# A change to a kernel

A Trainium2 kernel in raw Bass. Each change is traced through the code before it is run; then its result is given, and at the end why.

## The inputs

From the reference program:

~~~python
D_MODEL = 1024
BATCH = 1
SEQ = 1024
DEPTH = 2
DEC_BATCH = 8
DEC_SEQ = 1
PAST_LEN = 256
PAGE_SIZE = 128
N_MIXERS = 2
N_A_LAYERS = (DEPTH + 1) // 2
N_B_LAYERS = DEPTH // 2
WINDOWS = (128, 512, 2048)
DILATIONS = (1, 4, 16)
N_GROUPS = 3
A_HEADS = 8
A_HEAD_DIM = 64
A_BLOCK = 128
R_HEADS = 4
R_QK_DIM = D_MODEL // R_HEADS
R_V_DIM = 2 * R_QK_DIM
R_CHUNK = 128
FFN_HIDDEN = ((8 * D_MODEL + 3 * 256 - 1) // (3 * 256)) * 256
ROPE_THETA = 10000.0
EPS = 1e-6
kernel_name = "dilated_window_retention_hybrid_step"
_drawn_inputs = setup_inputs
def setup_inputs(seed: int = 0) -> dict:
    key = jax.random.key(seed)
    ks = jax.random.split(key, 24)
    f32 = jnp.float32
    def nrm(k, shape, scale):
        return scale * jax.random.normal(k, shape, f32)
    a_width = A_HEADS * A_HEAD_DIM
    r_in = R_HEADS * (2 * R_QK_DIM + 2 * R_V_DIM)
    return {
        "x_prompt": nrm(ks[0], (BATCH, SEQ, D_MODEL), 1.0),
        "x_sample": nrm(ks[1], (DEC_BATCH, DEC_SEQ, D_MODEL), 1.0),
        "cache_kv_g0": nrm(ks[2], (N_A_LAYERS, DEC_BATCH, min(WINDOWS[0], PAST_LEN), 2, A_HEADS, A_HEAD_DIM), 1.0),
        "cache_kv_g1": nrm(ks[3], (N_A_LAYERS, DEC_BATCH, min(WINDOWS[1], PAST_LEN), 2, A_HEADS, A_HEAD_DIM), 1.0),
        "cache_kv_g2": nrm(ks[4], (N_A_LAYERS, DEC_BATCH, min(WINDOWS[2], PAST_LEN), 2, A_HEADS, A_HEAD_DIM), 1.0),
        "state_retention": nrm(ks[5], (N_B_LAYERS, DEC_BATCH, R_HEADS, R_QK_DIM, R_V_DIM), 1.0),
        "mix_norm": 1.0 + nrm(ks[6], (DEPTH, D_MODEL), 0.1),
        "ffn_norm": 1.0 + nrm(ks[7], (DEPTH, D_MODEL), 0.1),
        "a_w_qkv": nrm(ks[8], (N_A_LAYERS, D_MODEL, N_GROUPS * 3 * a_width), D_MODEL ** -0.5),
        "a_q_norm": 1.0 + nrm(ks[9], (N_A_LAYERS, N_GROUPS, A_HEAD_DIM), 0.1),
        "a_k_norm": 1.0 + nrm(ks[10], (N_A_LAYERS, N_GROUPS, A_HEAD_DIM), 0.1),
        "a_w_o": nrm(ks[11], (N_A_LAYERS, a_width, D_MODEL), a_width ** -0.5),
        "r_w_in": nrm(ks[12], (N_B_LAYERS, D_MODEL, r_in), D_MODEL ** -0.5),
        "r_out_norm": 1.0 + nrm(ks[13], (N_B_LAYERS, R_HEADS, R_V_DIM), 0.1),
        "r_w_o": nrm(ks[14], (N_B_LAYERS, R_HEADS * R_V_DIM, D_MODEL), (R_HEADS * R_V_DIM) ** -0.5),
        "f_w_gate": nrm(ks[15], (DEPTH, D_MODEL, FFN_HIDDEN), D_MODEL ** -0.5),
        "f_w_up": nrm(ks[16], (DEPTH, D_MODEL, FFN_HIDDEN), D_MODEL ** -0.5),
        "f_w_down": nrm(ks[17], (DEPTH, FFN_HIDDEN, D_MODEL), FFN_HIDDEN ** -0.5),
    }
def setup_inputs(seed=0):
    import zlib
    import numpy as np
    out = dict(_drawn_inputs(seed))
    spreads = {}
    factors = {'a_q_norm': 2.956}
    for name, (base, spread) in spreads.items():
        noise = np.random.default_rng([zlib.crc32(name.encode()), seed]).standard_normal(out[name].shape)
        drawn = base * np.exp(spread * noise) if base else spread * noise
        out[name] = __import__('jax').numpy.asarray(drawn.astype(out[name].dtype))
    for name, factor in factors.items():
        out[name] = (out[name] * factor).astype(out[name].dtype)
    return out
~~~

## The kernel

This version passes the check below. Parts that the changes do not touch are left out, as marked.

~~~python
from contextlib import ExitStack
import concourse.bass as bass
from concourse import mybir
F32 = mybir.dt.float32
F32R = mybir.dt.float32r
ALU = mybir.AluOpType
ACT = mybir.ActivationFunctionType
AX = mybir.AxisListType
P = 128
D = 1024
KC = D // P
NS, NP = 8, 1024
# ... lines 13 to 18 left out
G, H, DH = 3, 8, 64
AW = H * DH
RH, RQ, RV = 4, 256, 512
# ... lines 22 to 25 left out
SLOTS = 3
CS = 3
# ... lines 28 to 42 left out
AU = G * NP // P
# ... lines 44 to 47 left out
AT_PIECES = [2 if a // 8 == 2 else 1 for a in range(AU)]
# ... lines 49 to 51 left out
TURN_ORDER = (1, 2, 0, 3)
# ... lines 53 to 61 left out
def residues(a):
    return a >= 16
def key_columns(a):
    if residues(a):
        return slice(P, P + DH)
    return slice(0 if AT_PREV[a] else P, 2 * P)
# ... lines 68 to 76 left out
    return sum(tile_stores(x) for x in range(b, n, QB))
# ... lines 78 to 84 left out
def trunk(nc, x, w, c, kv_cache, state_in, y, kv_p, kv_s, ret_p, ret_s, scratch):
    qkv_dram, acc_dram, q_dram, k_dram, v_dram, g_dram = scratch
    ctx = ExitStack()
    def sb(name, shape, dt=F32, scope=None):
        return (scope or ctx).enter_context(nc.sbuf_tensor(name, shape, dt))
    def sem(name):
        return ctx.enter_context(nc.semaphore(name))
# ... lines 92 to 116 left out
    ss = sb("ss", [P, 2, H], scope=top)
    rq = sb("rq", [P, 2, H], scope=top)
    ri = sb("ri", [P, 2, H], scope=top)
    qn = sb("qn", [P, H, DH], scope=top)
    qc = sb("qc", [P, H, DH], scope=top)
    qs = sb("qs", [P, H, DH], scope=top)
# ... lines 123 to 154 left out
    bS = sb("bS", [P, 2, NS, H], scope=A)
    bl = sb("bl", [NS * H, 4], scope=A)
    B = ExitStack()
    bK = sb("bK", [P, 2, 2, AW], scope=B)
    bQ = sb("bQ", [P, 2, 2, AW], scope=B)
    B2 = ExitStack()
    maskD = sb("maskD", [P, DH], scope=B2)
    aq = sb("aq", [P, 4, P], scope=B2)
    ak = sb("ak", [P, 2, 4, P], scope=B2)
    sc = sb("sc", [P, 2, H, 2 * P], scope=B2)
    pt = sb("pt", [P, H, 2, P], scope=B2)
    al = sb("al", [P, 2, H, DH + 2], scope=B2)
    sb("pad_attention", [P, 524], scope=B2)
    qkv = sb("qkv", [P, QS, 3, AW], scope=B2)
    maskP = sb("maskP", [P, 2 * P], scope=B2)
    B2.close()
    B2 = ExitStack()
    cb = sb("cb", [P, CS, G, H, DH + 2], scope=B2)
    cw = sb("cw", [P, 2, G, H], scope=B2)
    cm = sb("cm", [P, 4, H], scope=B2)
    cp = sb("cp", [P, AW], scope=B2)
    bV = sb("bV", [P, NS, 2, AW], scope=B2)
    B2.close()
    B.close()
    B = ExitStack()
    bP = sb("bP", [NS * H, 2 * P], scope=B)
    bM = sb("bM", [P, NS, NS * H], scope=B)
    bT = sb("bT", [P, 2, NS, NS * H], scope=B)
# ... lines 183 to 219 left out
    ps = ctx.enter_context(nc.psum_tensor("ps", [P, 8, 512], F32))
# ... lines 221 to 228 left out
    table_loaded = sem("table_loaded")
# ... lines 230 to 237 left out
    hid_hi, hid_ready = sem("hid_hi"), sem("hid_ready")
    rrope_step, rrope_done = sem("rrope_step"), sem("rrope_done")
    v_ready, silu_done = sem("v_ready"), sem("silu_done")
    turned_scaled, gate_ready = sem("turned_scaled"), sem("gate_ready")
    rstored = [sem(f"rstored{b}") for b in range(RW)]
    aqk_loaded = [sem(f"aqk_loaded{b}") for b in range(QS)]
    av_loaded = [sem(f"av_loaded{b}") for b in range(QS)]
    q_turned, k_turned, aq_ready, ak_ready = (sem(n) for n in ("q_turned", "k_turned", "aq_ready", "ak_ready"))
    s_done, s_masked, m_ready, p_ready = sem("s_done"), sem("s_masked"), sem("m_ready"), sem("p_ready")
    p_turned, pt_ready, pt_ready2, pv_done, acc_ready = (sem(n) for n in ("p_turned", "pt_ready", "pt_ready2", "pv_done", "acc_ready"))
    acc_stored = [sem(f"acc_stored{b}") for b in range(2)]
    cb_loaded = [sem(f"cb_loaded{b}") for b in range(CS)]
    c_max, c_step, cm_done, cw_exp, co_ready, co_turned, o_hi, o_lo = (sem(n) for n in ("c_max", "c_step", "cm_done", "cw_exp", "co_ready", "co_turned", "o_hi", "o_lo"))
    b_loaded = [sem(f"b_loaded{b}") for b in range(2)]
    b_prod, b_red = sem("b_prod"), sem("b_red")
    bv_loaded = [sem(f"bv_loaded{b}") for b in range(NS // 2)]
    b_scored, b_turned, b_step, b_exp, b_pturned, b_masked, b_pv, b_diag, b_out = (
        sem(n) for n in ("b_scored", "b_turned", "b_step", "b_exp", "b_pturned", "b_masked", "b_pv",
                         "b_diag", "b_out"))
    r_loaded = [sem(f"r_loaded{b}") for b in range(RS)]
    k_up, kd_ready, rs_done, sT_ready, qd_ready, ro_done, up_done, st_ready = (
        sem(n) for n in ("k_up", "kd_ready", "rs_done", "sT_ready", "qd_ready", "ro_done", "up_done", "st_ready"))
    rsq_half, rsq_added = sem("rsq_half"), sem("rsq_added")
    rsq_ready, rsum_done, rroot_ready, rstep, y_ready, y_hi, y_lo = (
        sem(n) for n in ("rsq_ready", "rsum_done", "rroot_ready", "rstep", "y_ready", "y_hi", "y_lo"))
# ... lines 263 to 267 left out
        sem(n) for n in ("zl_step", "zr_ready", "zo_ready", "zo_turned", "zy_step", "zy_hi", "zy_lo"))
# ... lines 269 to 285 left out
    def tok(t):
        return slice(t * TS, (t + 1) * TS)
# ... lines 288 to 291 left out
    with nc.Block() as block:
        @block.gpsimd
        def _(pool):
# ... lines 295 to 302 left out
            def square_sums(n):
                for x in range(TG):
                    for k in range(1, KC):
# ... lines 306 to 308 left out
                        if k == 1:
                            pool.tensor_tensor(out, sq[:, (a - 1) % 4, :], sq[:, a % 4, :], ALU.add).then_inc(sq_used, 2)
                        else:
                            pool.wait_ge(sq_used, a)
                            pool.tensor_tensor(out, out, sq[:, a % 4, :], ALU.add).then_inc(sq_used, 1)
# ... lines 314 to 318 left out
            for u in range(3, U_WO + SLOTS):
                pp, part = (u - SLOTS) // 2, (u - SLOTS) % 2
                pool.wait_ge(lo_ready[u % SLOTS], u // SLOTS)
                pool.wait_ge(job_done, 2 * MT * pp + tile_done(M_ORDER.index(0)) - 3 * (1 - part))
# ... lines 323 to 349 left out
            with pool.Fori(0, RH) as h:
                load(h, 0, first)
                load(h, 1, first)
                for ch in range(8):
                    pool.wait_ge(rsq_ready, h * 8 + (ch + 1))
                    pool.tensor_tensor(rsq[:, 0:2, :], rsq[:, 0:2, :], rsq[:, 2:4, :], ALU.add).then_inc(rsq_half, 1)
                    pool.wait_ge(rsq_half, h * 8 + (ch + 1))
                    pool.tensor_tensor(rsq[:, 0, :], rsq[:, 0, :], rsq[:, 1, :], ALU.add).then_inc(rsq_added, 1)
# ... lines 358 to 363 left out
        def _(sp):
# ... lines 365 to 368 left out
            for dst, src in ((small[:, :], c["small"]), (ident[:, :], c["ident"]),
                             (ropeC[:, :, :], c["ropeC"]), (ropeS[:, :, :], c["ropeS"]), (qkg[:, :, :], c["qkg"])):
                sp.dma_start(dst, src).then_inc(const_loaded, 16)
            sp.dma_start(xT[:, :, tok(2)], x[:, :, tok(2)]).then_inc(x_loaded[2], 16)
            for r, m in enumerate(M_ORDER):
                if r >= 3:
                    sp.wait_ge(row_sum, r - 2)
                for part in ([slice(32 * j, 32 * j + 32) for j in range(4)] if m == 0 else [slice(0, P)]):
                    rows = slice(0, 32) if m == 0 else slice(tile_columns(m), tile_columns(m) + P)
                    sp.dma_start(xr[part, r % 3, :], c["x_rows"][rows, :]).then_inc(xr_loaded[r % 3], 16)
            def pieces(src, a):
                g, i = a // 8, a % 8
                if g == 0:
                    return [(slice(0, P), src[i * P:(i + 1) * P, :])]
                if g == 1:
                    return [(slice(0, P), src.rearrange("(l r) n -> r l n", r=4)[i // 2, i % 2 * P:(i % 2 + 1) * P, :])]
                by_residue = src.rearrange("(l r) n -> r l n", r=16)
                return [(slice(q * 64, (q + 1) * 64), by_residue[2 * i + q, :, :]) for q in range(2)]
            def at_load(a, tensors, loaded):
                for s in tensors:
                    for part, src in pieces(qkv_dram[a // 8, s, NS:T, :], a):
                        sp.dma_start(qkv[part, unit_slot(a), s, :], src).then_inc(loaded[a % QS], 16)
            qk_tiles = 0
            for n in range(TILES):
                pp, m, b = n // MT, M_ORDER[n % MT], n % QB
                if n == TILES - MT:
# ... lines 395 to 399 left out
                    sp.dma_start(maskP[:, :], c["maskP"]).then_inc(table_loaded, 16)
# ... lines 401 to 405 left out
                dst = qkv_dram[pp // 3, pp % 3, :, :]
                if m == 0:
                    for j in range(4):
                        sp.dma_start(dst[0:NS, j * P:(j + 1) * P], ot[32 * j:32 * j + NS, b, 0:P]).then_inc(stored[b], 16)
                else:
                    sp.dma_start(dst[tile_columns(m):tile_columns(m) + P, :], ot[:, b, :]).then_inc(stored[b], 16)
            sp.wait_ge(job_done, J_WO)
            sp.wait_ge(rope_done, G * 2 * MT)
            sp.dma_start(maskD[:, :], c["maskD"]).then_inc(table_loaded, 16)
            def cache_rows(b, s):
                cols = slice(s * AW, (s + 1) * AW)
                return ((slice(0, P), 0, kv_cache[0][b, :, cols]),
                        (slice(0, 64), 1, kv_cache[1][b, :, cols].rearrange("(l r) n -> l r n", r=4)[:, 0, :]),
                        (slice(64, 80), 1, kv_cache[2][b, :, cols].rearrange("(l r) n -> l r n", r=16)[:, 0, :]),
                        (slice(80, 83), 1, qkv_dram[:, 1 + s, b, :]))
            def sample_load(b):
                if b >= 2:
                    sp.wait_ge(b_scored, b - 1)
                for part, tl, src in cache_rows(b, 0):
                    sp.dma_start(bK[part, b % 2, tl, :], src).then_inc(b_loaded[b % 2], 16)
                for part, tl, g in ((slice(0, P), 0, 0), (slice(0, 64), 1, 1), (slice(64, 80), 1, 2)):
                    n = part.stop - part.start
                    sp.dma_start(bQ[part, b % 2, tl, :], qkv_dram[g, 0, b, :].partition_broadcast(n)).then_inc(b_loaded[b % 2], 16)
                sp.dma_start(bQ[80:83, b % 2, 1, :], qkv_dram[:, 0, b, :]).then_inc(b_loaded[b % 2], 16)
            for a in range(2, QS):
                at_load(a, (0, 1), aqk_loaded)
                at_load(a, (2,), av_loaded)
            for b in range(QB):
                sp.wait_ge(stored[b], 16 * (stores_to(TILES, b) + 1))
            sample_load(0)
            sample_load(1)
            for a in range(AU):
                sp.wait_ge(acc_ready, a + 1)
                for part, dst in pieces(acc_dram[a // 8], a):
                    sp.dma_start(dst, al[part, a % 2, :, :].rearrange("p h n -> p (h n)")).then_inc(acc_stored[a % 2], 16)
                if 1 <= a and a + QS - 1 < AU:
                    at_load(a + QS - 1, (2,), av_loaded)
                if a + QS < AU:
                    at_load(a + QS, (0, 1), aqk_loaded)
                if 2 <= a + 1 < NS:
                    sample_load(a + 1)
                if a == NS + 2:
                    sp.wait_ge(b_scored, NS)
                    sp.dma_start(bM[:, :, :], c["blockmask"]).then_inc(table_loaded, 16)
                    sp.dma_start(bD[:, :], c["diagmask"]).then_inc(table_loaded, 16)
                    sp.dma_start(bE[:, :, :], c["select"]).then_inc(table_loaded, 16)
            for k in range(2):
                sp.wait_ge(acc_stored[k], 16 + 16 * sum(AT_PIECES[k::2]))
            def cb_load(m):
                rows = slice(C_ORDER[m] * P, (C_ORDER[m] + 1) * P)
                sp.dma_start(cb[:, m % CS, :, :, :].rearrange("p g h n -> p g (h n)"),
                             acc_dram[:, rows, :].rearrange("g p n -> p g n")).then_inc(cb_loaded[m % CS], 16)
            def bv_load(b):
                for part, tl, src in cache_rows(b, 1):
                    sp.dma_start(bV[part, b, tl, :], src).then_inc(bv_loaded[b // 2], 16)
# ... lines 461 to 478 left out
            sp.dma_start(cosR[:, :], c["cosR"]).then_inc(table_loaded, 16)
            sp.dma_start(sinR[:, :], c["sinR"]).then_inc(table_loaded, 16)
            sp.dma_start(ron[:, :, :], c["ron"]).then_inc(table_loaded, 16)
            def r1_stores(h):
                n = 0
                for dst in (q_dram, k_dram):
                    for t in T_ORDER:
                        sp.wait_ge(rrope_done, h * (2 * TG) + (n + 2))
                        sp.sem_inc(sp_gate, 1)
                        sp.dma_start(dst[bass.ds(h, 1), :, :, tok(t)].rearrange("a p f t -> (a p) f t"),
# ... lines 489 to 541 left out
            def chunk_loads(h, first=False):
# ... lines 543 to 545 left out
                if first:
                    sp.dma_start(eye[:, :, :, :], c["eye"]).then_inc(table_loaded, 16)
                    sp.dma_start(gsel[:, :], c["gsel"]).then_inc(table_loaded, 16)
# ... lines 549 to 592 left out
        def _(act):
# ... lines 594 to 599 left out
            def norm(n, x):
                t = T_ORDER[x] if n else x
                for k in range(KC):
                    if n or k == 0:
                        x_final(act, n, x, k)
                    act.activation(hH[:, k, tok(t)], xT[:, k, tok(t)], ACT.Copy, scale=gains[:, n, k:k + 1]).then_inc(h_hi, 1)
# ... lines 606 to 610 left out
            def root(n, x):
                act.wait_ge(sum_done, sum_index(n, x) + 1)
                act.activation(rt[:, T_ORDER[x], :], ps[:, sum_bank(n, x), 0:TS], ACT.Sqrt, bias=epsb, scale=1.0 / D).then_inc(root_ready, 1)
            def row_squares(r):
                act.wait_ge(xr_loaded[r % 3], 16 * (r // 3 + 1 + 3 * (r % 3 == M_ORDER.index(0))))
                act.activation(xr[:, r % 3, :], xr[:, r % 3, :], ACT.Square, accum_out=tokn[:, 3, M_ORDER[r]:M_ORDER[r] + 1]).then_inc(row_sum, 1)
# ... lines 617 to 619 left out
            for k in range(KC):
# ... lines 621 to 630 left out
                act.activation(hH[:, k, tok(0)], xT[:, k, tok(0)], ACT.Copy, scale=gains[:, 0, k:k + 1]).then_inc(h_hi, 1)
# ... lines 632 to 638 left out
            for n in range(TILES):
# ... lines 640 to 646 left out
                heads = 2 if m == 0 else H
                act.wait_ge(job_done, tile_done(n))
                if pp % 3 < 2:
                    k = qk_tiles % 2
                    for h in range(heads):
                        act.activation(junk[:, h * DH:(h + 1) * DH], ps[:, b, h * DH:(h + 1) * DH], ACT.Square,
                                       accum_out=ss[:, k, h:h + 1]).then_inc(head_sq, 1)
# ... lines 654 to 659 left out
                    if pp % 3 == 0:
                        act.activation(rq[:, k, 0:heads], ss[:, k, 0:heads], ACT.Sqrt, bias=tokn[:, 1, m:m + 1], scale=1.0).then_inc(root_q, 1)
                    else:
                        act.activation(rq[:, k, 0:heads], ss[:, k, 0:heads], ACT.Sqrt, bias=tokn[:, 0, m:m + 1], scale=1.0 / DH).then_inc(root_q, 1)
                    qk_tiles += 1
                else:
# ... lines 666 to 668 left out
                    act.activation(ot[:, n % QB, 0:heads * DH], ps[:, b, 0:heads * DH], ACT.Copy, scale=tokn[:, 2, m:m + 1]).then_inc(drained[b], 1)
                if n == MT - 1:
                    act.activation(tokn[:, 3, :], tokn[:, 0, :], ACT.Sqrt, scale=1.0 / EPS).then_inc(tok_root, 1)
# ... lines 672 to 674 left out
                act.sem_inc(drained[b], G * QKV_J // NB - len(range(b, TILES, NB)))
            def queries(f):
                act.wait_ge(q_turned, f + 1)
                if f:
                    act.wait_ge(s_done, 2 * f)
                act.activation(aq[:, :, :], ps[:, 0, :].rearrange("p (c t) -> p c t", c=4), ACT.Copy).then_inc(aq_ready, 1)
            def exps(f, xs):
                for x in xs:
                    w_ = sc[:, f % 2, x, key_columns(f)]
                    act.activation(w_, w_, ACT.Exp, bias=al[:, f % 2, x, DH:DH + 1],
                                   accum_out=al[:, f % 2, x, DH + 1:DH + 2]).then_inc(p_ready, 1)
            def turned_odd(a, n):
                q = TURN_ORDER[n]
                act.wait_ge(p_turned, 4 * a + n + 1)
                src = ps[:, 7, :].rearrange("p (x h t) -> p x h t", x=2, h=2)
                if AT_PREV[a]:
                    act.activation(pt[:, 2 * q:2 * q + 2, :, :], src, ACT.Copy).then_inc(pt_ready2, 1)
                else:
                    w = DH if residues(a) else P
                    act.activation(pt[:, 2 * q:2 * q + 2, 1, 0:w], src[:, :, 1, 0:w], ACT.Copy).then_inc(pt_ready2, 1)
            act.wait_ge(table_loaded, 16)
            def exps_half(a, half):
                act.wait_ge(m_ready, 2 * a + half + 1)
                exps(a, EXP_ORDER[4 * half:4 * half + 4])
            queries(0)
            queries(1)
            exps_half(0, 0)
            exps_half(0, 1)
            for a in range(AU):
                turned_odd(a, 1)
                turned_odd(a, 3)
                if a + 2 < AU:
                    queries(a + 2)
                if a + 1 < AU:
# ... lines 709 to 711 left out
            act.activation(bP[:, 0:211], bP[:, 0:211], ACT.Exp, bias=bl[:, 0:1], accum_out=bl[:, 1:2]).then_inc(b_exp, 1)
            cut_hi(U_WO + 2, J_WO)
            def tile_exp(m):
                act.wait_ge(c_max, 3 * m + 3)
                act.activation(cw[:, m % 2, :, :], cw[:, m % 2, :, :], ACT.Exp).then_inc(cw_exp, 1)
            tile_exp(0)
            for m in range(NP // P):
                act.wait_ge(c_step, 4 * m + 4)
                for hh in range(H):
                    part = cb[:, m % CS, 2, hh, 0:DH]
                    mult = act.activation(part, part, ACT.Copy, scale=cw[:, m % 2, 2, hh:hh + 1])
# ... lines 723 to 725 left out
                if m:
                    act.wait_ge(co_turned, m)
                    cols = slice(NS + C_ORDER[m - 1] * P, NS + (C_ORDER[m - 1] + 1) * P)
                    act.activation(oH[:, :, cols], ps[:, 6, :].rearrange("p (c t) -> p c t", c=4), ACT.Copy).then_inc(o_hi, 1)
            act.wait_ge(co_turned, NP // P)
            cols = slice(NS + C_ORDER[-1] * P, NS + (C_ORDER[-1] + 1) * P)
# ... lines 732 to 761 left out
            def r1_head(h, first):
# ... lines 763 to 769 left out
                if first:
                    act.wait_ge(ms_done, 1)
                    act.activation(tokn[:, 3, :], ps[:, 6, 0:2 * MT].rearrange("p (m a) -> p m a", a=2)[:, :, 0], ACT.Sqrt, bias=epsb,
                                   scale=1.0 / D).then_inc(tok_root, 1)
                n = 6
                unit_cut(2)
                for v, m in enumerate(M_ORDER):
# ... lines 777 to 780 left out
                    width = P if m == 0 else RV
# ... lines 782 to 786 left out
                for u in range(2):
                    unit_cut(4 + u)
                    for q in range(6):
# ... lines 790 to 792 left out
                        if first and u == 0 and q == 0:
                            act.wait_ge(table_loaded, 16 * 8)
                        act.wait_ge(silu_done, h * 12 + (u * 6 + q + 1))
                        act.activation(rw[:, n % RW, 0:TS], rw[:, n % RW, 0:TS], ACT.Copy,
                                       scale=ron[:, h, 2 * u + q % 2:2 * u + q % 2 + 1]).then_inc(gate_ready, 1)
# ... lines 798 to 800 left out
            def ro_head(h, last):
# ... lines 802 to 805 left out
                def z_scale(b):
                    act.wait_ge(z_loaded[b % RS], h * (32 * NS // RS) + 32 * (b // RS + 1))
                    act.activation(zS[:, b % RS, :, :], zS[:, b % RS, :, :], ACT.Copy, scale=g1).then_inc(z_scaled, 1)
                def y_root(ch):
                    act.wait_ge(rsum_done, h * 9 + (ch + 1))
                    act.activation(rr[:, ch % 2, :], ps[:, 6, 0:P], ACT.Sqrt, bias=epsb, scale=1.0 / RV).then_inc(rroot_ready, 1)
                for ch in range(8):
                    k = ch % 2
                    act.wait_ge(k_up, h * 8 + (ch + 1))
                    act.activation(kd[:, k, :, :], ps[:, 0, 0:2 * P].rearrange("p (f d) -> p f d", f=2), ACT.Copy,
                                   scale=kdec[ch]).then_inc(kd_ready, 1)
# ... lines 817 to 826 left out
                    act.activation(state[:, :, :], ps[:, 2:4, :], ACT.Copy, scale=grow[ch]).then_inc(st_ready, 2)
# ... lines 828 to 834 left out
                act.activation(zo[:, :], ps[:, 7, 0:P], ACT.Square, accum_out=zl[:, 0:1]).then_inc(zl_step, 1)
# ... lines 836 to 838 left out
                act.activation(zl[:, 1:2], ps[:, 6, P:P + 1], ACT.Sqrt, bias=epsb, scale=1.0 / RV).then_inc(zl_step, 1)
                act.wait_ge(zr_ready, h + 1)
                act.activation(zo[:, :], ps[:, 7, 0:P], ACT.Copy, scale=zl[:, 2:3]).then_inc(zo_ready, 1)
# ... lines 842 to 859 left out
        def _(pe):
# ... lines 861 to 926 left out
            for pp in range(PAIRS):
                for a in range(3):
                    for part in range(2):
                        if a == 0 and pp:
                            unit_ready(2 * pp + part)
                        for n in range(MT * pp + 3 * a, MT * pp + 3 * a + 3):
# ... lines 933 to 937 left out
                            tile_part((2 * pp + part) % SLOTS, part, m, b, xs0, {0: 0, 3: KC}.get(n)).then_inc(job_done, 1)
            def turn(f):
                k = f % QS
                pe.wait_ge(aqk_loaded[k], 32 * sum(AT_PIECES[k:f + 1:QS]))
# ... lines 942 to 951 left out
            def scores(f):
                pe.wait_ge(aq_ready, f + 1)
                pe.wait_ge(ak_ready, f + 1)
                if f:
                    pe.wait_ge(s_masked, 4 * f)
                for n, x in enumerate(HEAD_ORDER):
                    rows = slice(x // 4 * DH, (x // 4 + 1) * DH)
                    if n == 4 and f >= 2:
                        pe.wait_ge(acc_ready, f - 1)
# ... lines 961 to 1088 left out
            def r1_head(h, first):
                jj = 0
                for u in (0, 1, 2, 4, 5):
                    s = unit_ready(U_R1 + u, h, 6)
                    if u == 2:
                        for a in range(3):
                            for part in range(2):
                                if a == 0 and part == 1:
                                    unit_ready(U_R1 + 3, h, 6)
                                for v in range(3 * a, 3 * a + 3):
# ... lines 1099 to 1102 left out
                                    tile_part((U_R1 + 2 + part) % SLOTS, part, M_ORDER[v], v % NB, xs2).then_inc(job_done, 1)
# ... lines 1104 to 1122 left out
            def ro_head(h, last):
                for q in range(NB):
                    pe.wait_ge(drained[q], free(J_RO + q, h, RO_J))
                def keys(ch):
                    k = ch % RS
                    pe.wait_ge(r_loaded[k], h * (64 * 8 // RS) + 64 * (ch // RS + 1))
                    pe.wait_ge(kd_ready, h * 8 + (ch + 1))
                    c_ = chunk_slot(ch)
                    for f in range(2):
                        mm = pe.transpose(ps[:, 0, f * P:(f + 1) * P], rkT[:, c_, f, :], ident[:, :])
                    mm.then_inc(k_up, 1)
                    pe.wait_ge(sT_ready, h * 8 + (ch + 1))
                    for f in range(2):
                        mm = pe.matmul(ps[:, 1, 0:P], rkT[:, c_, f, :], rqT[:, c_, f, :], start=(f == 0), stop=(f == 1))
                    mm.then_inc(rs_done, 1)
# ... lines 1138 to 1179 left out
                def before(n):
# ... lines 1181 to 1184 left out
                    if n == 2:
                        pe.wait_ge(st_ready, h * 16 + 16)
                        pe.wait_ge(zl_step, h * 2 + 1)
                        pe.wait_ge(table_loaded, 16 * 10)
# ... lines 1189 to 1206 left out
        def _(dve):
            tt, ts, stt = dve.tensor_tensor, dve.tensor_scalar, dve.scalar_tensor_tensor
            def cut_lo(u, i=0, per_u=0):
                s = u % SLOTS
                dve.wait_ge(hi_ready[s], hi_ready_at(u, i, per_u))
                tt(wL[:, s, :], raw[:, s, :], wH[:, s, :], ALU.subtract).then_inc(lo_ready[s], 1)
# ... lines 1213 to 1237 left out
            def block_low(u, k):
                cols = slice(k * AW, (k + 1) * AW)
                return tt(wL[:, u, cols], raw[:, u, cols], wH[:, u, cols], ALU.subtract)
# ... lines 1241 to 1266 left out
            for n in range(TILES):
# ... lines 1268 to 1272 left out
                if n < MT:
                    dve.wait_ge(row_sum, n + 1)
                    for row, times in ((0, 1.0), (1, 64.0)):
                        ts(tokn[:, row, m:m + 1], tokn[:, 3, m:m + 1], times * EPS / D, times * EPS * EPS, ALU.mult, ALU.add)\
# ... lines 1277 to 1282 left out
                k, heads = qk_tiles % 2, 2 if m == 0 else H
# ... lines 1284 to 1293 left out
                tt(qc[:, 0:heads, :], qn[:, 0:heads, :], ropeC[:, m:m + 1, :].broadcast_to([P, heads, DH]), ALU.mult).then_inc(rope_step, 1)
                for a in range(2):
                    tt(qs[:, 0:heads, a * 32:(a + 1) * 32], qn[:, 0:heads, (1 - a) * 32:(2 - a) * 32],
                       ropeS[:, m:m + 1, a * 32:(a + 1) * 32].broadcast_to([P, heads, 32]), ALU.mult).then_inc(rope_step, 1)
                steps += 3
                dve.wait_ge(rope_step, steps)
                dve.wait_ge(stored[n % QB], 16 * (stores_to(n, n % QB) + 1))
                tt(ot[:, n % QB, 0:heads * DH].rearrange("p (h d) -> p h d", h=heads), qc[:, 0:heads, :], qs[:, 0:heads, :], ALU.add)\
                    .then_inc(rope_done, 1)
                qk_tiles += 1
            def keys(f):
                dve.wait_ge(k_turned, f + 1)
                dve.tensor_copy(ak[:, f % 2, :, :], ps[:, 1, :].rearrange("p (c t) -> p c t", c=4)).then_inc(ak_ready, 1)
            def masked(f, half):
                keys_in = key_columns(f)
                width = keys_in.stop - keys_in.start
                mask = maskD[:, :] if residues(f) else maskP[:, keys_in]
                if f == 16 and half == 0:
# ... lines 1312 to 1319 stand in the diff
                    dve.wait_ge(acc_stored[k], 16 + 16 * sum(AT_PIECES[k:f:2]))
                dve.wait_ge(s_masked, 4 * f + 2 * half + 2)
                for q in TURN_ORDER[2 * half:2 * half + 2]:
                    x = slice(2 * q, 2 * q + 2)
                    mx = dve.tensor_reduce(al[:, k, x, DH:DH + 1], sc[:, k, x, key_columns(f)], AX.X, ALU.max, negate=True)
                mx.then_inc(m_ready, 1)
            def turned_even(a, n):
                q = TURN_ORDER[n]
                dve.wait_ge(p_turned, 4 * a + n + 1)
                src = ps[:, 6, :].rearrange("p (x h t) -> p x h t", x=2, h=2)
                if AT_PREV[a]:
                    dve.tensor_copy(pt[:, 2 * q:2 * q + 2, :, :], src).then_inc(pt_ready, 1)
                else:
                    w = DH if residues(a) else P
                    dve.tensor_copy(pt[:, 2 * q:2 * q + 2, 1, 0:w], src[:, :, 1, 0:w]).then_inc(pt_ready, 1)
            def sample_scores(b):
                for tl, n, done in ((0, P, b_red), (1, 83, b_scored)):
                    dve.wait_ge(b_prod, 2 * b + tl + 1)
                    dve.tensor_reduce(bS[0:n, tl, b, :], bK[0:n, b % 2, tl, :].rearrange("p (h d) -> p h d", h=H), AX.X, ALU.add)\
                        .then_inc(done, 1)
            dve.wait_ge(table_loaded, 16)
            keys(0)
            for half in range(2):
                masked(0, half)
                maxima(0, half)
            keys(1)
            for a in range(AU):
                if a + 1 < AU:
                    masked(a + 1, 0)
                turned_even(a, 0)
                if a + 1 < AU:
                    masked(a + 1, 1)
                if a + 1 < AU and residues(a + 1):
                    maxima(a + 1, 0)
                    turned_even(a, 2)
                    maxima(a + 1, 1)
                    if a + 2 < AU:
                        keys(a + 2)
                else:
                    turned_even(a, 2)
                    if a + 2 < AU:
                        keys(a + 2)
                    if a + 1 < AU:
                        maxima(a + 1, 0)
                        maxima(a + 1, 1)
                dve.wait_ge(pv_done, a + 1)
                dve.tensor_copy(al[:, a % 2, :, 0:DH], ps[:, 2, :].rearrange("p (x d) -> p x d", x=H)).then_inc(acc_ready, 1)
                if 1 <= a <= NS:
                    sample_scores(a - 1)
            def low_o(m):
                dve.wait_ge(o_hi, m + 1)
                cols = slice(NS + C_ORDER[m] * P, NS + (C_ORDER[m] + 1) * P)
                tt(oL[:, :, cols], ps[:, 6, :].rearrange("p (c t) -> p c t", c=4), oH[:, :, cols], ALU.subtract).then_inc(o_lo, 1)
            def weights(m):
                c_, k = m % CS, m % 2
                dve.wait_ge(cb_loaded[c_], 16 * (m // CS + 1))
                tt(cm[:, 0, :], cb[:, c_, 0, :, DH], cb[:, c_, 1, :, DH], ALU.min).then_inc(c_max, 1)
                dve.wait_ge(c_max, 3 * m + 1)
                tt(cm[:, 1, :], cm[:, 0, :], cb[:, c_, 2, :, DH], ALU.min).then_inc(c_max, 1)
                dve.wait_ge(c_max, 3 * m + 2)
                tt(cw[:, k, :, :], cm[:, 1:2, :].broadcast_to([P, G, H]), cb[:, c_, :, :, DH], ALU.subtract).then_inc(c_max, 1)
            def normed_weights(m):
                c_, k, n = m % CS, m % 2, 4 * m
                dve.wait_ge(cw_exp, 2 * m + 1)
                tt(cb[:, c_, :, :, DH], cw[:, k, :, :], cb[:, c_, :, :, DH + 1], ALU.mult).then_inc(c_step, 1)
                dve.wait_ge(c_step, n + 1)
                dve.tensor_reduce(cm[:, 2, :], cb[:, c_, :, :, DH].rearrange("p g h -> p h g"), AX.X, ALU.add).then_inc(c_step, 1)
# ... lines 1387 to 1389 left out
                tt(cw[:, k, :, :], cw[:, k, :, :], cm[:, 3:4, :].broadcast_to([P, G, H]), ALU.mult).then_inc(c_step, 1)
# ... lines 1391 to 1394 left out
            dve.tensor_reduce(bl[:, 0:1], bP[:, 0:211], AX.X, ALU.max, negate=True).then_inc(b_step, 1)
# ... lines 1396 to 1400 left out
            dve.wait_ge(table_loaded, 16 * 5)
            for tl, n in ((0, P), (1, 83)):
                tt(bT[0:n, tl, :, :], ps[0:n, 4, tl * 64:(tl + 1) * 64].rearrange("p (a c) -> p a c", a=1).broadcast_to([n, NS, 64]),
                   bM[0:n, :, :], ALU.mult).then_inc(b_masked, 1)
            def combine(m):
# ... lines 1406 to 1409 left out
                for g in range(2):
                    tt(cb[:, c_, g, :, 0:DH], cb[:, c_, g, :, 0:DH],
                       cw[:, k, g, :].rearrange("p (h a) -> p h a", a=1).broadcast_to([P, H, DH]), ALU.mult)\
# ... lines 1413 to 1416 left out
                tt(cb[:, c_, 0, :, 0:DH], cb[:, c_, 0, :, 0:DH], cb[:, c_, 1, :, 0:DH], ALU.add).then_inc(cm_done, 1)
# ... lines 1418 to 1421 left out
                tt(cp[:, :].rearrange("p (hp par d) -> p par hp d", hp=4, par=2),
                   cb[:, c_, 0, :, 0:DH].rearrange("p (par hp) d -> p par hp d", par=2),
                   cb[:, c_, 2, :, 0:DH].rearrange("p (par hp) d -> p par hp d", par=2), ALU.add).then_inc(co_ready, 1)
            def out_drain(j0, n, i=0, per_j=0):
# ... lines 1426 to 1428 left out
                tt(xT[:, d, tok(t)], ps[:, j % NB, 0:TS], xT[:, d, tok(t)], ALU.add).then_inc(drained[j % NB], 1)
# ... lines 1430 to 1451 left out
            tt(bA[:, :], ps[:, 7, 0:AW // 2], bD[:, :], ALU.mult).then_inc(b_diag, 1)
# ... lines 1453 to 1455 left out
            tt(oL[:, :, 0:NS], ps[:, 7, 0:4 * NS].rearrange("p (c t) -> p c t", c=4), oH[:, :, 0:NS], ALU.subtract).then_inc(o_lo, 1)
# ... lines 1457 to 1459 left out
            def ffn_turn(i, j0, u0, n=None, n_next=None, last=False):
                cut_lo(u0 + 2, i, 3)
                h0 = 6 * FG * (j0 == J_FFN1)
                def hidden(p):
# ... lines 1464 to 1467 left out
                    tt(ur[:, p % 3, :], ur[:, p % 3, :], gt[:, p % 3, :], ALU.mult).then_inc(us_ready, 1)
# ... lines 1469 to 1471 left out
                    tt(hidL[:, f, tok(t)], ur[:, p % 3, :], hidH[:, f, tok(t)], ALU.subtract).then_inc(hid_ready, 1)
                for p in range(6):
# ... lines 1474 to 1483 left out
                    tt(gt[:, p % 3, :], ps[:, jg % NB, 0:TS], rt[:, t, :], ALU.mult).then_inc(drained[jg % NB], 1)
                    dve.wait_ge(job_done, i * FFN_J + (ju + 1))
                    tt(ur[:, p % 3, :], ps[:, ju % NB, 0:TS], rt[:, t, :], ALU.mult).then_inc(drained[ju % NB], 1)
# ... lines 1487 to 1490 left out
                for x, t in enumerate(T_ORDER):
                    for d in range(KC):
# ... lines 1493 to 1495 left out
                        tt(xT[:, d, tok(t)], ps[:, j % NB, 0:TS], xT[:, d, tok(t)], ALU.add).then_inc(drained[j % NB], 1)
# ... lines 1497 to 1503 left out
            def r1_head(h, first):
                n = 0
                for u, scale in ((0, 1.0), (1, RQ ** -0.5)):
                    cut_lo(U_R1 + u + 2, h, 6)
                    for x, t in enumerate(T_ORDER):
# ... lines 1509 to 1513 left out
                        if first and u == 0:
                            recip(2, x)
                            dve.wait_ge(table_loaded, 16 * 8)
                            tt(cosR[:, tok(t)], cosR[:, tok(t)], rt[:, t, :], ALU.mult).then_inc(turned_scaled, 1)
                            tt(sinR[:, tok(t)], sinR[:, tok(t)], rt[:, t, :], ALU.mult).then_inc(turned_scaled, 1)
# ... lines 1519 to 1525 left out
                        stt(out=un[:, 0, :], in0=x1, scalar=scale, in1=cosR[:, tok(t)], op0=ALU.mult, op1=ALU.mult).then_inc(rrope_step, 1)
                        stt(out=un[:, 1, :], in0=x2, scalar=scale, in1=sinR[:, tok(t)], op0=ALU.mult, op1=ALU.mult).then_inc(rrope_step, 1)
                        stt(out=un[:, 2, :], in0=x2, scalar=scale, in1=cosR[:, tok(t)], op0=ALU.mult, op1=ALU.mult).then_inc(drained[b2], 1)
                        stt(out=un[:, 3, :], in0=x1, scalar=scale, in1=sinR[:, tok(t)], op0=ALU.mult, op1=ALU.mult).then_inc(drained[b1], 1)
                        dve.wait_ge(rstored[n % RW], r_stored(h, n))
                        dve.wait_ge(rrope_step, steps + 2)
                        tt(rw[:, n % RW, 0:TS], un[:, 0, :], un[:, 1, :], ALU.subtract).then_inc(rrope_step, 1)
# ... lines 1533 to 1535 left out
                        tt(rw[:, n % RW, TS:2 * TS], un[:, 2, :], un[:, 3, :], ALU.add).then_inc(rrope_done, 1)
# ... lines 1537 to 1542 left out
                for u in range(2, 6):
# ... lines 1544 to 1546 left out
                    for q in range(6):
# ... lines 1548 to 1551 left out
                        tt(rw[:, n % RW, 0:TS], ps[:, jj % NB, 0:TS], rt[:, T_ORDER[q // 2], :], ALU.mult).then_inc(drained[jj % NB], 1)
# ... lines 1553 to 1555 left out
            def ro_head(h, last):
                dve.wait_ge(head_loaded, h * 48 + 48)
                def y_rest(ch):
# ... lines 1559 to 1563 left out
                    tt(ry[:, k, :, :], ps[:, 4 + k, :].rearrange("p (e t) -> p e t", e=4),
                       rr[:, k, :].rearrange("p (a t) -> p a t", a=1).broadcast_to([P, 4, P]), ALU.mult).then_inc(rstep, 1)
                    dve.wait_ge(rstep, n + 2)
                    tt(ry[:, k, :, :], ry[:, k, :, :], rg[:, chunk_slot(ch), :, :], ALU.mult).then_inc(y_ready, 1)
                def y_low(ch):
                    dve.wait_ge(y_hi, h * 8 + (ch + 1))
                    cols = slice(NS + ch * P, NS + (ch + 1) * P)
                    tt(yL[:, :, cols], ry[:, ch % 2, :, :], yH[:, :, cols], ALU.subtract).then_inc(y_lo, 1)
                def turn(ch):
                    dve.wait_ge(r_loaded[ch % RS], h * (64 * 8 // RS) + 64 * (ch // RS + 1))
                    tt(qd[:, ch % 2, :, :], rqT[:, chunk_slot(ch), :, :], qdec[:, :].rearrange("p (a t) -> p a t", a=1).broadcast_to([P, 2, P]), ALU.mult).then_inc(qd_ready, 1)
                def z_add(b):
                    dve.wait_ge(z_scaled, h * NS + (b + 1))
                    for f in range(2):
                        stt(out=zS[:, b % RS, f, :], in0=zV[:, b % RS, :], scalar=zq[:, 1, f, b:b + 1], in1=zS[:, b % RS, f, :],
                            op0=ALU.mult, op1=ALU.add).then_inc(z_new, 1)
                turn(0)
                for ch in range(8):
                    k = ch % 2
                    dve.wait_ge(rs_done, h * 8 + (ch + 1))
                    tt(sT[:, k, :], ps[:, 1, 0:P], dmask[:, :], ALU.mult).then_inc(sT_ready, 1)
                    if ch < 2:
                        turn(ch + 1)
                    if ch == 0:
                        dve.wait_ge(zqg_loaded, h * 48 + 48)
                        dve.wait_ge(table_loaded, 16 * 10)
# ... lines 1590 to 1616 left out
                tt(zy[:, :, :], ps[:, 6, 0:P].rearrange("p (e r) -> p e r", e=4)[:, :, 0:NS], zg[:, :, :], ALU.mult).then_inc(zy_step, 1)
                dve.wait_ge(zy_hi, h + 1)
                tt(yL[:, :, 0:NS], zy[:, :, :], yH[:, :, 0:NS], ALU.subtract).then_inc(zy_lo, 1)
# ... lines 1620 to 1655 left out
        for half in range(2):
# ... lines 1657 to 1724 left out
        return nc.dram_tensor(name, shape, F32, kind="ExternalOutput").ap()
# ... lines 1726 to 1760 left out
~~~

## The check

Each version is built for the chip and then run in the instruction-level simulator with its race detector on. The run must end, and the outputs must be finite and agree with the reference within bounds. A version can fail by a data race, a semaphore race, a deadlock, NaN or inf, wrong values, a read of memory that it has not written, or a refusal by the build. The simulator fills memory that was never written with NaN and refuses most reads of bytes that still belong to an earlier tile.

## Change 1, to the kernel above

~~~diff
--- before.py
+++ after.py
@@ -1312,8 +1312,10 @@
                     dve.wait_ge(table_loaded, 32)
                 dve.wait_ge(s_done, 2 * f + half + 1)
                 for q in TURN_ORDER[2 * half:2 * half + 2]:
-                    tt(sc[:, f % 2, 2 * q:2 * q + 2, keys_in], ps[:, 2 + q, :].rearrange("p (x w) -> p x w", x=2)[:, :, keys_in],
-                       mask.rearrange("p (x w) -> p x w", x=1).broadcast_to([P, 2, width]), ALU.add).then_inc(s_masked, 1)
+                    for x in (2 * q, 2 * q + 1):
+                        red = dve.tensor_tensor_reduce(sc[:, f % 2, x, keys_in], ps[:, 2 + q, (x % 2) * 256 + keys_in.start:(x % 2) * 256 + keys_in.stop], mask,
+                                                       -1.0, 3e38, ALU.add, ALU.min, al[:, f % 2, x, DH:DH + 1])
+                    red.then_inc(s_masked, 1)
             def maxima(f, half):
                 k = f % 2
                 if half == 0:
~~~

### Trace

1. There is one hunk, in `masked(f, half)`. The `tt` add covering two heads becomes two `dve.tensor_tensor_reduce` calls, one per head. Each reads `ps[:, 2 + q, ...]` (banks 2 to 5) and `mask`, and writes `sc[:, f % 2, x, keys_in]`. Each has a new output, `al[:, f % 2, x, DH:DH + 1]`, with constants -1.0, 3e38 and ops add and min. `s_masked` is now incremented by the second call only. `maxima` appears only as context.

2. Shapes. For `AT_PREV[f]` true, `keys_in` is 0:256, so head x even reads columns 0:256 of its bank and x odd reads 256:512. Otherwise it is 128:256, giving 128:256 and 384:512. For f >= 16 it is 128:192, and `maskD` has 64 columns. All three operands are `[P, width]`. There is one PSUM input and one SBUF input, which respects the limit of one PSUM tensor input. Bounds close.

3. `s_masked` count. Each half visits two q values, giving 2 increments per half and 4 per f, as before. `maxima` waits on `4 * f + 2 * half + 2`: 2 and 4 for f=0, 94 for f=23, half 0. `scores` waits on `4 * f`. The first head of a pair has no increment of its own. The Trainium skill's TensorE and PSUM pages call VectorE a strict FIFO, and the second call follows on the same queue. The count therefore still stands for both heads.

4. Is the new scalar needed? `maxima` still runs `dve.tensor_reduce(al[:, k, x, DH:DH + 1], sc[...], AX.X, ALU.max, negate=True)`, after waiting on `s_masked`. So column DH is rewritten before `m_ready` releases `exps`. The accumulator column is written twice, with a semaphore wait between the two writes. That pair closes.

5. Who else uses column DH of `al`? ScalarE reads it as bias in `exps`. SP stores all of `al[part, a % 2, :, :]`, columns 0 to 65, to `acc_dram`, incrementing `acc_stored[a % 2]`. The DMA starts after `sp.wait_ge(acc_ready, a + 1)`. `al` has two slots, so unit f reuses the slot of unit f-2.

6. Which wait protects that reuse? In `maxima` it is `dve.wait_ge(acc_stored[k], 16 + 16 * sum(AT_PIECES[k:f:2]))`, under `half == 0`. For f=2, k=0 the value is 16+16=32, which means the store of unit 0 has landed. `masked` has no such wait. Its printed waits are `table_loaded` at f=16 and `s_done >= 2 * f + half + 1`.

7. First trips. Before the loop, `masked(0, ...)` writes slot 0, with nothing stored yet. At a=0, `masked(1, 0)` writes slot 1, also unused by a store. The a=0 trip ends with `dve.tensor_copy(al[:, 0, :, 0:DH], ...)`, which takes `acc_ready` to 1. SP then issues the DMA that reads `al[:, 0, :, :]`. At a=1 the first DVE work is `masked(2, 0)`, which writes `al[:, 0, x, 64]` for the heads of q=1 and 2. `maxima(2, 0)`, with its wait for 32, comes later in that trip.

8. Could `s_done >= 5` imply that the store landed? `scores(2)` waits on `aq_ready` 3, `ak_ready` 3, `s_masked` 8, and at n=4 on `acc_ready` 1. The last says the copy into `al` finished, not that the DMA finished reading it. `queries(2)` waits on `q_turned` and `s_done`, and `keys(2)` waits on `k_turned`. In `turn`, the printed wait is on `aqk_loaded`, whose early loads for a in 2 to QS-1 are issued before the store. SP itself waits on `acc_stored` only after its AU loop. Some lines of `turn` and `scores` are left out, but no printed link reaches the store's completion. The write to column 64 and the DMA read are unordered.

9. Middle trip: at a=9, `masked(10, 0)` writes slot 0 while unit 8's store, released by `acc_ready` 9, may be reading it. Last: at a=22, `masked(23, 0)` writes slot 1 against unit 21's two-piece store. The same gap occurs for each f from 2 to 23. If the overwrite wins, the stored negated maximum belongs to another unit, and `weights` later uses it.

10. Earlier readers on ScalarE: `exps(f-2)` precedes the `p_ready` that its transposes and PV depend on, and DVE has waited for `pv_done` f-1 before `masked(f)`. The exp bias read is therefore not the exposed one.

11. Value suspicion: does -1.0 scale the elementwise output as well as the reduced value? `exps` applies Exp with no negative scale, so a negated `sc` would give wrong attention. `maxima` would still bound the exponents, making that finite. The Trainium skill does not say how this instruction applies the constant, so this stays a second possible fault.

12. Ranking. The unordered write into `al` against the store DMA is present from f=2 on every schedule and is met in mid-run, before any output comparison. Possible wrong values from -1.0 come second, and a refusal of the new instruction third. The forecast is a data race on `al` column DH.

Verdict before the run: it fails with a data race (chance of passing: 4 in 100).

### Result

The version failed with a data race.

~~~text
RaceCondition: Single-core race (core 0)
READ(al) without proper synchronization with prior op WRITE(al) which is DVE instruction #786, but this READ is only synchronized with DVE instructions through #785. The current op is SDMA packets on HWDGE queue of SP (qSPDynamicHW) engines 0,1,2,3,4,5,6,7,8,9,10,11,12,13,14,15 (#160 on engine 0).
Prior Instruction I-15514 : DVE TENSOR_TENSOR_REDUCE_ADD_MIN wait:S[s_done]>=5 out=[dt.float32@sc_set+512:[[4096, 128], [1, 256]], dt.float32@al_set+196:[[1056, 128], [1, 1]]] in=[dt.float32@ps_set+1536:[[4096, 128], [1, 256]], dt.float32@maskP_set:[[256, 128], [1, 256]], 300000000000000000000000000000000000000, -1] isa_opcode=174 verify=True op_name=TENSOR_TENSOR_REDUCE_ADD_MIN rd1_en=True subdim=0 shape=CustomDveShape.TTSS imm2=0.0 row=1 perf_max=0 stateful=False 
Current Instruction I-811 :  SP DMACopy wait:S[acc_ready]>=1 out=[dt.float32@acc_rows_set:[[528, 128], [1, 528]]] in=[dt.float32@al_set:[[1056, 128], [1, 528]]] queue=qSPDynamicHW mode=Copy oob_is_err=True cce_op=AluOpType.bypass single_packet=False ant_dge_precooked=True  update:S[acc_stored0]+=16
~~~

## Trying a fix

Steps 6 to 9 found this race. VECTOR instruction #786 writes `al_set+196`, row element 64 of head q=1's odd member after `s_done` 5, in `masked(2, 0)`. SP's store, released by `acc_ready` 1, still reads slot 0. The wait must precede the fused calls. Step 11's suspicion also needs curing: constant 1.0 keeps `sc` unnegated.

~~~diff
--- before.py
+++ after.py
@@ -1311,14 +1311,14 @@
                 if f == 16 and half == 0:
                     dve.wait_ge(table_loaded, 32)
+                if half == 0:
+                    dve.wait_ge(acc_stored[f % 2], 16 + 16 * sum(AT_PIECES[f % 2:f:2]))
                 dve.wait_ge(s_done, 2 * f + half + 1)
                 for q in TURN_ORDER[2 * half:2 * half + 2]:
                     for x in (2 * q, 2 * q + 1):
                         red = dve.tensor_tensor_reduce(sc[:, f % 2, x, keys_in], ps[:, 2 + q, (x % 2) * 256 + keys_in.start:(x % 2) * 256 + keys_in.stop], mask,
-                                                       -1.0, 3e38, ALU.add, ALU.min, al[:, f % 2, x, DH:DH + 1])
+                                                       1.0, 3e38, ALU.add, ALU.min, al[:, f % 2, x, DH:DH + 1])
                     red.then_inc(s_masked, 1)
             def maxima(f, half):
                 k = f % 2
-                if half == 0:
-                    dve.wait_ge(acc_stored[k], 16 + 16 * sum(AT_PIECES[k:f:2]))
                 dve.wait_ge(s_masked, 4 * f + 2 * half + 2)
                 for q in TURN_ORDER[2 * half:2 * half + 2]:
~~~

For f=2 the wait asks for 32, so unit 0's store has finished before column DH is written; the same holds up to f=23. That store needs only `acc_ready` f-1, raised in an earlier trip, so no cycle appears. With 1.0, `sc` holds score plus mask wherever the constant acts, and `maxima` overwrites the reduced value with the negated maximum. The fused minimum is therefore unused. What remains is the instruction's untested behaviour and the unprinted first 16 of `acc_stored`. Chance of passing: 87 in 100.

The patched version passed the check.

The run confirms that waiting for the store before the fused calls cures the race; no chip ran it. The constant 1.0 was never tested alone. Masking now waits earlier for the store. The fused minimum goes unused, as the fused value already did in change 1, where `maxima` overwrote it too. "head q=1's odd member" is false: 196 is 2·66+64, the even head 2. "needs only `acc_ready` f-1" omits SP's earlier `b_scored` waits.

## Why change 1 failed

The deciding rule comes from the Trainium skill's overview: engines run independently, and unsynchronised access to the same memory is a real hazard, so an engine's write over a DMA's source has to be ordered after that DMA's completion. Before the change, DVE wrote `al` only in `maxima` and the later copy, both behind the wait on `acc_stored[k]`. A chip could store another unit's value in column 64, so it could be harmed (not run).

The trace in hindsight. The forecast was right, and for the real cause. Step 7 found the pair and step 8 closed the only escape, that `s_done` might imply a landed store. Step 8 rested partly on left-out lines of `turn` and `scores`; the race shows that they do not order this pair.

Step 11's doubt about -1.0 is not settled, because both cures went in together. The patched version leaves the scores unnegated, and `maxima` still supplies the bias, so its pass does not show how -1.0 would have acted.

To carry over. When a fused instruction gains a second output into a buffer that a DMA store reads, check that the new write too is ordered after that store's completion, by a wait or a chain of waits, and not only the older write of the same bytes.
